# A change to a kernel

A Trainium2 kernel in Tile. Each change is traced through the code before it is run; then its result is given, and at the end why.

## The inputs

From the reference program:

~~~python
D_MODEL = 1024
BATCH = 1
SEQ = 512
DEPTH = 1
ATTN_HEADS = 8
ATTN_HEAD_DIM = 64
ATTN_WIDTH = ATTN_HEADS * ATTN_HEAD_DIM
KV_LATENT = 128
IDX_HEADS = 8
IDX_HEAD_DIM = 64
TOPK_MAX = 256
Q_BLOCK = 128
POOL_WINDOWS = (2, 4, 8, 16)
POOL_GROUP = 128
POOL_WIDTH = len(POOL_WINDOWS) * POOL_GROUP
N_EXPERTS = 32
TOP_K_EXPERTS = 4
D_FF = 1024
SWIGLU_LIMIT = 7.0
SWIGLU_ALPHA = 1.702
MOE_BLOCK = 128
DEEPNORM_ALPHA = (2.0 * DEPTH) ** 0.25
DEEPNORM_BETA = (8.0 * DEPTH) ** -0.25
LN_EPS = 1e-5
N_MOD = 6
IN_SIZES = (ATTN_WIDTH, KV_LATENT, IDX_HEADS * IDX_HEAD_DIM, IDX_HEAD_DIM, IDX_HEADS, POOL_WIDTH, 2 * D_MODEL)
IN_COLS = sum(IN_SIZES)
kernel_name = 'hybrid_dsa_pool_moe_deepnorm_block'
_drawn_inputs = setup_inputs
def setup_inputs(seed: int = 0) -> dict:
    key = jax.random.key(seed)
    ks = jax.random.split(key, 24)
    f32 = jnp.float32
    L, D, E, F, R = DEPTH, D_MODEL, N_EXPERTS, D_FF, KV_LATENT
    nrm = lambda k, shape, s: jax.random.normal(k, shape, f32) * s
    return {
        'x': nrm(ks[0], (BATCH, SEQ, D), 1.0),
        'c': nrm(ks[1], (BATCH, D), 1.0),
        'w_ada': nrm(ks[2], (L, D, N_MOD * D), 0.5 * D ** -0.5),
        'b_ada': nrm(ks[3], (L, N_MOD * D), 0.01),
        'w_in': nrm(ks[4], (L, D, IN_COLS), D ** -0.5),
        'kv_norm_g': 1.0 + nrm(ks[5], (L, R), 0.02),
        'w_uk': nrm(ks[6], (L, R, ATTN_HEADS, ATTN_HEAD_DIM), R ** -0.5),
        'w_uv': nrm(ks[7], (L, R, ATTN_HEADS, ATTN_HEAD_DIM), R ** -0.5),
        'w_pool_group': nrm(ks[8], (L, len(POOL_WINDOWS), POOL_GROUP, POOL_GROUP), POOL_GROUP ** -0.5),
        'pool_scale': 1.0 + nrm(ks[9], (L, POOL_WIDTH), 0.02),
        'w_branch_attn': nrm(ks[10], (L, ATTN_WIDTH, D), ATTN_WIDTH ** -0.5),
        'w_branch_pool': nrm(ks[11], (L, POOL_WIDTH, D), POOL_WIDTH ** -0.5),
        'w_out': nrm(ks[12], (L, D, D), D ** -0.5 * DEEPNORM_BETA),
        'ln1_g': 1.0 + nrm(ks[13], (L, D), 0.02),
        'ln1_b': nrm(ks[14], (L, D), 0.02),
        'w_router': nrm(ks[15], (L, D, E), D ** -0.5),
        'b_router': nrm(ks[16], (L, E), 0.01),
        'w_gate_up': nrm(ks[17], (L, E, D, 2 * F), D ** -0.5),
        'b_gate_up': nrm(ks[18], (L, E, 2 * F), 0.01),
        'w_down': nrm(ks[19], (L, E, F, D), F ** -0.5 * DEEPNORM_BETA),
        'b_down': nrm(ks[20], (L, E, D), 0.01),
        'ln2_g': 1.0 + nrm(ks[21], (L, D), 0.02),
        'ln2_b': nrm(ks[22], (L, D), 0.02),
    }
def setup_inputs(seed=0):
    import zlib
    import numpy as np
    out = dict(_drawn_inputs(seed))
    spreads = {}
    factors = {'b_ada': 5.966,
     'kv_norm_g': 34.57,
     'pool_scale': 119.619,
     'b_router': 22.889,
     'b_gate_up': 55.741,
     'b_down': 39.512,
     'ln2_g': 21.023,
     'ln2_b': 21.408}
    for name, (base, spread) in spreads.items():
        noise = np.random.default_rng([zlib.crc32(name.encode()), seed]).standard_normal(out[name].shape)
        drawn = base * np.exp(spread * noise) if base else spread * noise
        out[name] = __import__('jax').numpy.asarray(drawn.astype(out[name].dtype))
    for name, factor in factors.items():
        out[name] = (out[name] * factor).astype(out[name].dtype)
    return out
~~~

## The kernel

This version passes the check below. Parts that the changes do not touch are left out, as marked.

~~~python
from contextlib import ExitStack
from itertools import chain, cycle
import concourse.bass as bass
import concourse.tile as tile
from concourse import mybir
from concourse.masks import make_identity
from concourse._compat import with_exitstack
import concourse._compat as _compat
def _quiet(msg, *args, **kwargs):
    pass
_compat.warn_once_per_call_stack = _quiet
_compat.log.warn_once_per_call_stack = _quiet
bass.log.warn_once_per_call_stack = _quiet
F32 = mybir.dt.float32
FR = mybir.dt.float32r
BF = mybir.dt.bfloat16
I32 = mybir.dt.int32
AF = mybir.ActivationFunctionType
OP = mybir.AluOpType
AX = mybir.AxisListType
P = 128
S = 512
D = 1024
KD = D // P
NT = S // P
H = 8
HD = 64
R = 128
E = 32
FF = 1024
TOPK = 128
Q0, CK0, QI0, KI0, WI0, U0, G0 = 0, 512, 640, 1152, 1216, 1224, 1736
ALPHA = 2.0 ** 0.25
EPS = 1e-5
NEG = -3.0e38
TAKEN = -3.3e38
BIG = 1.0e30
LIMIT = 7.0
SWI = 1.702
# ... lines 40 to 46 stand in the diff
AT_ONCE = ("bias", "aT", "p_two", "p_all", "x_le", "p_cnt", "p_kc", "p_rank", "x_scr", "p_pick", "sl_v0", "sl_rd0", "sl_un", "sl_wr0", "xg", "p_mat", "perm_i")
LAST = ("wp", "usum", "relu", "dist", "wpg", "ckv", "bada")
KINDS = "NNNNNNNNTNNTNNWWWWWWWWWWWWNNNNNN"
FIRST = 1
TRIPLE, WIDE, NARROW = (tuple(j for j in range(E) if KINDS[j] == kind) for kind in "TWN")
RANKED = tuple(range(FIRST)) + TRIPLE + WIDE + NARROW[FIRST:]
@with_exitstack
def tile_hybrid_block(ctx, tc, x, c, w_ada, b_ada, w_in, kv_norm_g, w_uk, w_uv, w_pool_group,
                      pool_scale, w_branch_attn, w_branch_pool, w_out, ln1_g, ln1_b, w_router,
                      b_router, w_gate_up, b_gate_up, w_down, b_down, ln2_g, ln2_b, out):
    nc = tc.nc
    x2, out2 = x[0], out[0]
    w_ada, w_in = w_ada[0], w_in[0]
    w_gate_up, b_gate_up, w_down, b_down = w_gate_up[0], b_gate_up[0], w_down[0], b_down[0]
    psum = ctx.enter_context(tc.tile_pool(name="psum", bufs=1, space=bass.MemoryType.PSUM))
    consts = ctx.enter_context(tc.tile_pool(name="consts", bufs=1))
    stream = ctx.enter_context(tc.tile_pool(name="stream", bufs=1))
    dram = ctx.enter_context(tc.tile_pool(name="dram", bufs=1, space=bass.MemoryType.DRAM))
    keep = ctx.enter_context(tc.tile_pool(name="keep", bufs=1))
    front, wp_tags = ExitStack(), chain(("wp",) + PARTS + FIRST_PAIRS, cycle(("wp",) + PARTS))
    ft = front.enter_context(tc.tile_pool(name="front", bufs=1))
    ft_last = front.enter_context(tc.tile_pool(name="front_last", bufs=1))
    ctx.enter_context(tc.manual_schedule())
    def bank(tag, shape=None, dt=F32):
        bufs = {"a": 4, "b": 2, "c": 2}[tag]
        return psum.tile(shape or [P, 512], dt, name="ps_" + tag, tag=tag, bufs=bufs)
    def raw_tile(shape):
        return stream.tile(shape, F32, name="raw", tag="raw", bufs=RAW)
    def slot(shape, tag, dt=F32, bufs=1, name=None):
        pool = stream if tag in LASTING else ft_last if tag in LAST else ft
        return pool.tile(shape, dt, name=name or tag, tag=tag, bufs=bufs)
    def kept(shape, name, dt=F32, bufs=1):
        return keep.tile(shape, dt, name=name, tag=name, bufs=bufs)
    class Feed:
        def __init__(self):
            self.queue, self.tiles, self.inflight, self.marks, self.limit = [], {}, 0, set(), RAW
        def add(self, key, load, ring=True, after=None):
            self.queue.append((key, load, ring, after))
        def pump(self):
            while self.queue:
                key, load, ring, after = self.queue[0]
                if (ring and self.inflight >= self.limit) or (after is not None and after not in self.marks):
                    return
                self.queue.pop(0)
                self.tiles[key] = load()
                self.inflight += ring
        def done(self):
            self.inflight -= 1
            self.pump()
        def mark(self, name):
            self.marks.add(name)
            self.pump()
    class Weights:
        def __init__(self, at):
            self.at = at
        def gate_up(self, rows):
            def load(w, k):
                nc.sync.dma_start(w, self.matrix(w_gate_up)[k * P:(k + 1) * P, :])
            return [lambda w, k=k: load(w, k) for k in rows]
        def matrix(self, w):
            e = self.at()
            return w[e] if isinstance(e, int) else w[bass.ds(e, 1)].rearrange("o k n -> (o k) n")
        def down(self):
            def load(w, q):
                nc.sync.dma_start(w.rearrange("p (a n) -> p a n", a=2), self.matrix(w_down)[
                    q * 2 * P:(q + 1) * 2 * P, :].rearrange("(a p) n -> p a n", p=P))
            return [lambda w, q=q: load(w, q) for q in range(KD // 2)]
    moe = {}
    def expert_of(j):
        if j < FIRST:
            return lambda: j
        box = []
        def at():
            if not box:
                box.append(nc.values_load(moe["perm_i"][0:1, j:j + 1], engines=[mybir.EngineType.SP],
                                          min_val=0, max_val=E - 1))
            return box[0]
        return at
    def phases_of():
        order, late = [], None
        for j in range(E):
            if j in TRIPLE + (FIRST, E - 1):
                order += [late, ("G", j)]
            else:
                order += [("G", j)] + ([late] if late else [])
            late = ("D", j)
        return order + [late]
    def sources_of(order):
        w = [Weights(expert_of(j)) for j in range(E)]
        return [(f, KINDS[j]) for kind, j in order
                for f in (w[j].gate_up(range(KD)) if kind == "G" else w[j].down())]
    class Stream:
        def __init__(self, sources, slots, early=()):
            self.sources, self.slots, self.early = list(sources), list(slots), list(early)
            self.queue, self.held, self.parts, self.count, self.spent = [], [], 0, 0, None
            self.split_from = min(i for i, (_, kind) in enumerate(self.sources) if kind != "N")
        def load(self, more):
            for _ in range(more):
                if not self.sources:
                    return
                slot_of = self.slots[0]
                if slot_of in self.early and self.count > self.split_from - AHEAD - 2:
                    self.slots.pop(0)
                    continue
                w = slot_of()
                self.slots.append(self.slots.pop(0))
                src, kind = self.sources.pop(0)
                src(w)
                self.count += 1
                chunk = {"w": w, "whole": kind == "N", "kept": kind == "T", "done": False}
                self.queue.append(chunk)
                self.held.append(chunk)
        def release(self, chunk):
            chunk["done"] = True
            while self.held and self.held[0]["done"]:
                self.held.pop(0)
                self.load(1)
        def unsplit(self):
            return [c for c in self.queue[:AHEAD + 1] if not c["whole"] and "lo" not in c]
        def halve(self, n):
            n = min(n, AHEAD + 1 - sum("hi" in c for c in self.queue))
            for c in [c for c in self.unsplit() if "hi" not in c][:max(n, 0)]:
                c["hi"] = part_tile("w_hi")
                nc.scalar.activation(c["hi"], c["w"], AF.Copy)
        def fetch(self):
            if not self.unsplit() or self.parts > AHEAD:
                return
            c = self.unsplit()[0]
            if "hi" not in c:
                self.halve(1)
            c["lo"] = part_tile("w_lo")
            nc.vector.tensor_sub(c["lo"], c["w"], c["hi"].bitcast(F32))
            self.parts += 1
            if not c["kept"]:
                self.release(c)
        def next(self, ahead=AHEAD):
            if self.spent is not None:
                self.release(self.spent)
                self.spent = None
            while self.parts < ahead + 1 and self.unsplit():
                self.fetch()
            c = self.queue.pop(0)
            if not c["whole"]:
                self.parts -= 1
            if not c["done"]:
                self.spent = c
            return c
    def raw_slot(shape=(P, 2048), dt=F32, name="raw"):
        return raw_tile(list(shape))
# ... lines 196 to 202 stand in the diff
    ring_slots, late_slots, last_slot = [raw_slot] * RAW, [slot_at(tag) for tag in LATE], slot_at("x_1")
    early_slots = [slot_at(tag) for tag in EARLY + PARTS]
    feed, ada_feed = Feed(), Feed()
    ones = consts.tile([P, 1], F32, name="ones")
    nc.vector.memset(ones, 1.0)
    warm = slot([P, 1], "warm")
    nc.scalar.activation(warm, ones, AF.Sigmoid)
    cp = slot([12, P], "cp")
    nc.scalar.dma_start(cp[0:8], c.rearrange("b (k p) -> (b k) p", p=P))
    nc.scalar.dma_start(cp[8:12], pool_scale.rearrange("b (k p) -> (b k) p", p=P))
    bada = slot([12, 512], "bada")
    nc.scalar.dma_start(bada, b_ada.rearrange("b (n q) -> (b n) q", q=512))
    def loader(shape, *parts, tile_of=raw_tile, eng=nc.sync):
        def load():
            w = tile_of(shape)
            for view, src in parts:
                eng.dma_start(view(w), src)
            return w
        return load
    whole = lambda w: w
    w_in_v = w_in.rearrange("(k p) n -> p k n", p=P)
    wba = w_branch_attn[0].rearrange("(k p) n -> p k n", p=P)
    wbp = w_branch_pool[0].rearrange("(k p) n -> p k n", p=P)
    wo = w_out[0].rearrange("(k p) n -> p k n", p=P)
    def ada_src(n, k):
        return w_ada[k * P:(k + 1) * P, n * 2048:(n + 1) * 2048]
    w_ada_v = w_ada[:, 0:2048].rearrange("(k p) (i o n) -> p k i o n", p=P, i=2, o=4)
    def add_ada1(o):
        for q in range(2):
            feed.add(("ada1", o, q), loader([P, 4, 2, 256], *[
                (lambda w, i=i: w[:, :, i], w_ada_v[:, 4 * q:4 * q + 4, i, o, :]) for i in range(2)]))
    x_two = [kept([P, 2, D], f"x_{o}") for o in range(2)]
    x_t = [x_two[t // 2][:, t % 2] for t in range(NT)]
    def load_x(o):
        cs = slice(o * 256, (o + 1) * 256)
        for i in range(2):
            nc.sync.dma_start(x_two[i][:, :, cs], x2[2 * i * P:(2 * i + 2) * P, cs].rearrange("(t p) n -> p t n", p=P))
    ADA_SLOTS, ADA_AFTER = ("X", "Y", "X", "Y", "X", "X", "X", "X"), (-1, -1, 0, 1, 2, 4, 5, 6)
    def add_ada(g):
        for j in range(2):
            ada_feed.add(("ada2", g, j), loader([P, 2048], (whole, ada_src(1 + g // 4, 2 * (g % 4) + j)), tile_of=lambda sh, tag={
                "X": ("C3", "D1"), "Y": ("B2", "B3")}[ADA_SLOTS[g]][j]: slot(sh, tag, name="ada2"), eng=nc.gpsimd),
                     ring=False, after=("ada2", ADA_AFTER[g]))
    for g in range(8):
        add_ada(g)
    def add_cols(key, col, width=256):
        feed.add(key, loader([P, KD, width], (whole, w_in_v[:, :, col:col + width])))
    add_cols("ki", KI0, HD + H)
    for o, cols in enumerate(((("qi", 0), QI0), (("qi", 1), QI0 + 256), ("ckv", CK0, R), None)):
        feed.add(("x", o), lambda o=o: load_x(o), ring=False)
        add_ada1(o)
        if cols:
            add_cols(*cols)
    small = {}
    def small_loads(*rows):
        def load():
            for name, shape, tag, src in rows:
                small[name] = slot(shape, tag, name=name)
                nc.sync.dma_start(small[name], src)
        return load
    feed.add("small", small_loads(("kvg", [P, R], "kvg", kv_norm_g.to_broadcast([P, R])),
                                  ("wuk", [P, 512], "u", w_uk[0].rearrange("r h d -> r (h d)")),
                                  ("wpg", [P, 4, P], "wpg", w_pool_group[0].rearrange("g c d -> c g d"))),
             ring=False)
    add_cols(("q", 0), Q0)
    add_cols(("q", 1), Q0 + 256)
    add_cols(("u", 0), U0)
    add_cols(("u", 1), U0 + 256)
    for g in range(4):
        add_cols(("g", 4 + g), G0 + (4 + g) * 256)
        if g % 2 == 0:
            feed.add(("bp", g // 2), loader([P, 4, 512], (whole, wbp[:, :, g * 256:g * 256 + 512])))
# ... lines 275 to 286 left out
    dist = slot([P, S], "dist")
    nc.gpsimd.iota(dist, pattern=[[1, S]], base=-(S - P), channel_multiplier=-1,
# ... lines 289 to 297 left out
    nc.vector.tensor_scalar(negm, dist[:, S - P:], 0.0, NEG, op0=OP.is_gt, op1=OP.mult)
    before = slot([P, P], "before", BF)
    nc.vector.tensor_scalar(before, dist[:, S - P:], 0.0, None, op0=OP.is_gt)
# ... lines 301 to 309 left out
    slots = consts.tile([P, P], BF, name="slots")
    nc.vector.tensor_scalar(slots, dist[:, S - P:], row, 1.0, op0=OP.add, op1=OP.add)
# ... lines 312 to 326 left out
    nc.vector.tensor_scalar(spare, row, float(S), None, op0=OP.add)
    exps = consts.tile([P, E], F32, name="exps")
    nc.gpsimd.iota(exps, pattern=[[1, E]], base=0, channel_multiplier=0, allow_small_or_imprecise_dtypes=True)
    pick_e = consts.tile([P, E], FR, name="pick_e")
# ... lines 331 to 340 left out
    nc.vector.tensor_scalar(fixed, row32, float(FIRST), float(S * E * 2), op0=OP.is_lt, op1=OP.mult)
    pick8 = consts.tile([40, 8], F32, name="pick8")
    nc.vector.tensor_reduce(pick8, ident[0:40, 0:40].rearrange("p (i b) -> p b i", b=8), axis=AX.X, op=OP.add)
    acc_rows = dram.tile([S + P, D], F32, name="acc_rows")
    mod_parts = dram.tile([4, 8, 512], F32, name="mod_parts")
    h2_rows = dram.tile([S, D], F32, name="h2_rows")
    ps = bank("c")
# ... lines 348 to 361 left out
    acc = slot([P, 4, 2, 256], "C0", name="acc")
    mod1 = slot([P, 4, 2, 2], "mod1")
    xT = slot([P, 4, S], "B1", name="xT")
    hv = slot([P, 4, S], "B0", name="hv")
    h_hi = [slot([P, 4, S], f"A{i}", FR, name="h_hi") for i in range(2)]
    h_lo = [slot([P, 4, S], f"A{i + 2}", FR, name="h_lo") for i in range(2)]
# ... lines 368 to 384 left out
        ps = bank("c", [P, 2, 2])
# ... lines 386 to 392 left out
        ps = bank("c")
# ... lines 394 to 401 left out
    def split(raw, view, width, eng=nc.vector):
        pair = slot([P, 2, KD, width], next(wp_tags), FR, name="wp")
# ... lines 404 to 409 left out
    def add_units(key, n=2):
        for j in range(n):
            units.append((key, split, lambda w, j=j: w[:, :, j * P:(j + 1) * P], P, j == n - 1))
    def add_wide(key, j):
        units.append((key, split, lambda w: w[:, :, j * 256:(j + 1) * 256], 256, j == 1))
    for g in range(2):
        add_units(("qi", g))
    units.append(("ckv", split, whole, R, True))
# ... lines 418 to 428 left out
    pairs = []
    def one_pair():
        key, f, view, width, last = units.pop(0)
        raw = feed.tiles[key]
        if width == 256:
            v = view(raw)
            pair = slot([P, 2, 4, 256], next(wp_tags), FR, name="wp")
# ... lines 436 to 441 left out
        pairs.append(pair)
    def fill_pairs():
        while len(pairs) < 3 and units:
            one_pair()
    def next_pair():
        fill_pairs()
        return pairs.pop(0)
    def proj_part(ps, w, ks):
        last = KD - 1
        for part, h in ((0, hh), (1, hh), (0, hl)):
            for k in ks:
                nc.tensor.matmul(ps, w[:, part, k, :], h(k), start=(k == part == 0 and h is hh), stop=(k == last and h is hl))
    def proj():
        w = next_pair()
        ps = bank("a")
# ... lines 457 to 461 left out
    begun = [0] * 6
    def prepare(o):
# ... lines 464 to 469 left out
        while len(pairs) < min(3 + 2 * o, 6):
            one_pair()
    prepare(0)
    for o, at in enumerate((3, 4, 5, 6)):
        for i, w in enumerate(list(pairs)):
            if i == at:
                prepare(o + 1)
            proj_part(outs[i], w, range(begun[i], 2 * o + 2))
            begun[i] = 2 * o + 2
        if o == 0:
            prepare(1)
    pairs.clear()
# ... lines 482 to 484 left out
        ps, w = bank("c"), [ada_feed.tiles["ada2", g, j] for j in range(2)]
# ... lines 486 to 496 left out
    nc.vector.tensor_scalar(dsel[0], dist[:, S - P:], 0.0, -BIG, op0=OP.is_gt, op1=OP.mult)
    nc.vector.tensor_add(dsel[0], dsel[0], dist[:, S - P:])
    relu = slot([P, 2, S], "relu")
    def score_pair(b, j):
        n, dm = (b + 1) * P, dsel[b]
        ps = [bank("b") for _ in range(2)]
# ... lines 503 to 518 left out
    def top_round(b, r):
# ... lines 520 to 523 left out
        if r == TOPK // 8 - 1:
            nc.vector.tensor_scalar(dm, dm, TAKEN, BIG, op0=OP.is_equal, op1=OP.mult)
            nc.vector.scalar_tensor_tensor(dm, dm, -BIG, dist[:, S - n:], op0=OP.add, op1=OP.add)
        return 2 * (n / 960 + 0.07)
    def drain(budget):
        cost = 0.0
        if pair_q:
            b, j = pair_q.pop(0)
# ... lines 532 to 534 left out
        while top_q and cost < budget:
            cost += top_round(*top_q.pop(0))
    BUDGET, STEP_BUDGET = 3.6, 3.0
    kiT = slot([P, S], "kiT")
    wiT = slot([HD + H, S], "pooled", name="wiT")
    qiT = slot([P, 4, S], "C1", name="qiT")
# ... lines 541 to 547 left out
    nc.gpsimd.dma_start(acc_rows[S:, :], zero)
    wi = slot([P, NT, H], "wi")
    ckv = slot([P, NT, R], "ckv")
    ckvT = slot([P, S], "ckvT")
    ssum = slot([P, NT], "ssum")
    sq = hv[:, 0, 0:R]
    nc.scalar.copy(ckvT, firsts[5])
    ps = bank("b", [P, NT, H])
    for t in range(NT):
        nc.tensor.transpose(ps[:, t, :], wiT[HD:, t * P:(t + 1) * P], ident[HD:HD + H, HD:HD + H])
    nc.vector.tensor_copy(wi, ps)
    pair_q.extend((b, j) for b in (3, 2, 1) for j in range(4))
    def normal_ckv():
        ps = bank("c", [P, NT, R])
        for t in range(NT):
            nc.tensor.transpose(ps[:, t, :], ckvT[:, t * P:(t + 1) * P], ident)
        for t in range(NT):
            nc.scalar.activation(sq, ps[:, t, :], AF.Square, accum_out=ssum[:, t:t + 1])
        nc.vector.tensor_scalar(ssum, ssum, 1.0 / R, EPS, op0=OP.mult, op1=OP.add)
        nc.scalar.activation(ssum, ssum, AF.Sqrt)
        nc.vector.reciprocal(ssum, ssum)
        for t in range(NT):
            nc.vector.scalar_tensor_tensor(ckv[:, t, :], ps[:, t, :], ssum[:, t:t + 1], small["kvg"],
                                           op0=OP.mult, op1=OP.mult)
    qT = slot([P, 4, S], "C0", name="qT")
    wukT = slot([P, 4, P], "bada", name="wukT")
    for j in range(4):
        nc.scalar.copy(qT[:, j, :], proj())
        if j == 0:
            normal_ckv()
        if j == 1:
            ps = bank("c")
            for t in range(NT):
                nc.tensor.transpose(ps[:, t * P:(t + 1) * P], ckv[:, t, :], ident)
            nc.scalar.copy(ckvT, ps)
        if j == 2:
            ps = bank("c")
            for i in range(4):
                nc.tensor.transpose(ps[:, i * P:(i + 1) * P], small["wuk"][:, i * P:(i + 1) * P], ident)
            nc.scalar.mul(wukT, ps.rearrange("p (j r) -> p j r", j=4), HD ** -0.5)
        if j % 2:
            ada_group()
        drain(BUDGET)
    yp = [slot([P, 4, S], tag, FR, name="yp") for tag in ("B0", "B1")]
    up, us = slot([P, PAD + S], "u"), slot([P, 2, PAD + S], "usum")
    nc.gpsimd.memset(up[:, 0:PAD], 0.0)
    nc.gpsimd.memset(us[:, :, 0:PAD], 0.0)
    def pool_window(g, ps):
        win = 2 << g
        nc.scalar.copy(up[:, PAD:], ps)
        cur, step, i = up, 1, 0
        while step < win:
            nxt = us[:, i % 2]
            nc.vector.tensor_add(nxt[:, PAD:], cur[:, PAD:], cur[:, PAD - step:PAD + S - step])
            cur, step, i = nxt, step * 2, i + 1
        pooled = slot([P, S], "pooled")
        cnt = slot([P, 16], "cnt")
        nc.vector.scalar_tensor_tensor(pooled, cur[:, PAD:], 1.0 / win, up[:, PAD:], op0=OP.mult, op1=OP.subtract)
        nc.vector.tensor_scalar(cnt, inv_n, float(win), None, op0=OP.min)
        nc.vector.reciprocal(cnt, cnt)
        nc.vector.tensor_mul(cnt, cnt, cur[:, PAD:PAD + 16])
        nc.vector.tensor_sub(pooled[:, 0:16], cnt, up[:, PAD:PAD + 16])
        return g, pooled
    def pool_linear(g, pooled):
        o = bank("c")
        nc.tensor.matmul(o, small["wpg"][:, g, :], pooled, start=True, stop=True)
        sc = cpT[:, 8 + g:9 + g]
        nc.scalar.activation(yp[0][:, g, :], o, AF.Copy, scale=sc)
        nc.vector.scalar_tensor_tensor(yp[1][:, g, :], o, sc, yp[0][:, g, :].bitcast(F32),
                                       op0=OP.mult, op1=OP.subtract)
    late = None
    for g in range(4):
        ps = proj()
        if late:
            pool_linear(*late)
        late = pool_window(g, ps)
        if g % 2 == 0:
# ... lines 625 to 637 stand in the diff
            n = 2 * g + i
            nc.scalar.activation(yb[n // 4][:, n % 4, :], proj(), AF.Sigmoid)
            if late:
                pool_linear(*late)
                late = None
            if i == 0:
                ada_group()
                if g == 3:
                    late_loads()
            drain(2.6)
        w = next_pair()
        for i in range(2):
            n = 2 * g + i
            v = yb[n // 4][:, n % 4, :]
            nc.vector.tensor_mul(v, branch(w, i, yp), v)
            drain(0.6)
    def selected(b):
        while any(v[0] == b for v in pair_q + top_q):
            drain(0.1)
    ga = [slot([P, 4, S], tag, name="ga") for tag in ("C3", "D1")]
    def ga_tile(n):
        nc.scalar.copy(ga[n // 4][:, n % 4, :], proj())
    ya_raw = slot([P, 4, S], "C1", name="ya_raw")
    units_at = [(b, g) for b in (3, 0, 2, 1) for g in range(2)]
    ql = [slot([P, 4, P], tag, name="ql") for tag in ("kiT", "pooled")]
    pT = slot([P, 2, 512], "usum", name="pT")
    oT = slot([P, 2, 512], "relu", name="oT")
    state = {}
    def queries(b):
        qs = slice(b * P, (b + 1) * P)
        for i in range(2):
            hp = slice(i * HD, (i + 1) * HD)
            ps = bank("b", [P, 4, P])
            for j in range(4):
                nc.tensor.matmul(ps[:, j, :], wukT[hp, j, :], qT[hp, j, qs], start=True, stop=True)
            (nc.scalar.copy if i else nc.vector.tensor_copy)(ql[i], ps)
    def logits(u):
        b, g = units_at[u]
        n = (b + 1) * P
        lg = slot([P, 4, S], f"B{u % 2}", name="lg")
        mx = slot([P, 4], "mx", bufs=2)
        sm = slot([P, 4], "sm", bufs=2)
        for i in range(4):
            h = 4 * g + i
            ps = bank("a")
            nc.tensor.matmul(ps[:, 0:n], ql[h % 2][:, h // 2, :], ckvT[:, 0:n], start=True, stop=True)
            nc.vector.scalar_tensor_tensor(lg[:, i, 0:n], dsel[b], 2.0 ** -(h + 1), ps[:, 0:n],
                                           op0=OP.mult, op1=OP.add)
        state[u] = lg, mx, sm
    def exponentials(u):
        lg, mx, sm = state[u]
        n = (units_at[u][0] + 1) * P
        nc.vector.tensor_reduce(mx, lg[:, :, 0:n], axis=AX.X, op=OP.max, negate=True)
        for i in range(4):
            nc.scalar.activation(lg[:, i, 0:n], lg[:, i, 0:n], AF.Exp, bias=mx[:, i:i + 1],
                                 accum_out=sm[:, i:i + 1])
    def weights(u):
        b, g = units_at[u]
        n = (b + 1) * P
        lg, _, sm = state[u]
        nc.vector.reciprocal(sm, sm)
        for i in range(4):
            nc.vector.tensor_scalar(lg[:, i, 0:n], lg[:, i, 0:n], sm[:, i:i + 1], None, op0=OP.mult)
    def outputs(u):
        b, g = units_at[u]
        lg = state[u][0]
        o_ps = bank("b")
        def turn(s):
            ps = bank("c")
            for i in range(4):
                nc.tensor.transpose(ps[:, i * P:(i + 1) * P], lg[:, i, s * P:(s + 1) * P], ident)
            (nc.vector.tensor_copy if s % 2 else nc.scalar.copy)(pT[:, s % 2], ps)
        turn(0)
        for s in range(b + 1):
            if s < b:
                turn(s + 1)
            nc.tensor.matmul(o_ps, ckv[:, s, :], pT[:, s % 2], start=(s == 0), stop=(s == b))
        nc.scalar.copy(oT[:, u % 2], o_ps)
    def values(u):
        b, g = units_at[u]
        ps = bank("b", [P, 2, P])
        for i in range(4):
            h = 4 * g + i
            nc.tensor.matmul(ps[(h % 2) * HD:(h % 2 + 1) * HD, i // 2, :], small["wuv"][:, h * HD:(h + 1) * HD],
                             oT[:, u % 2, i * P:(i + 1) * P], start=True, stop=True)
        nc.scalar.copy(ya_raw[:, 2 * g:2 * g + 2, b * P:(b + 1) * P], ps)
    def later_rows(v):
        nc.sync.dma_start(v[0:32], mod_parts.rearrange("i b q -> (i b) q"))
        nc.sync.dma_start(v[32:40], b_ada[:, 2 * D:].rearrange("b (n q) -> (b n) q", q=512))
        return v
    def mod_row(rows, r):
        ps = bank("c")
        nc.tensor.matmul(ps, pick8[:, r:r + 1].to_broadcast([40, P]), rows, start=True, stop=True)
        return ps
    queries(3)
    selected(3)
    logits(0)
    exponentials(0)
    ga_tile(0)
    for u in range(1, 8):
        if units_at[u][1] == 0:
            queries(units_at[u][0])
            selected(units_at[u][0])
        weights(u - 1)
        logits(u)
        outputs(u - 1)
        exponentials(u)
        drain(STEP_BUDGET)
# ... lines 746 to 761 stand in the diff
    g1 = [slot([P, 512], tag, name="gate1") for tag in ("u", "ckvT")]
    nc.gpsimd.dma_start(a2, ln1_g.to_broadcast([P, D]))
    nc.gpsimd.dma_start(b2, ln1_b.to_broadcast([P, D]))
    ln1_cols = slot([P, 2, KD], "inv_n", name="ln1_cols")
    for i, v in enumerate((ln1_g, ln1_b)):
        nc.gpsimd.dma_start(ln1_cols[:, i], v.rearrange("o (k p) -> p (o k)", p=P))
    a1 = [slot([P, 512], tag, name="a1") for tag in ("dist", "wpg")]
    b1 = [slot([P, 512], tag, name="b1") for tag in ("ckv", "bada")]
    for o in range(2):
        for v, src in ((a1[o], ln1_g), (b1[o], ln1_b)):
            nc.sync.dma_start(v, src[:, o * 512:(o + 1) * 512].to_broadcast([P, 512]))
    def residual(t, *engines):
        for o, eng in zip(range(2), engines or (nc.gpsimd, nc.gpsimd)):
            v = x_t[t][:, o * 512:(o + 1) * 512]
            eng.tensor_mul(v, v, a1[o])
            eng.tensor_add(v, v, b1[o])
    def keep_rows(t):
        nc.gpsimd.dma_start(acc_rows[t * P:(t + 1) * P, :], x_t[t])
    def fill_rows(r):
        cs = slice((r % 2) * 512, (r % 2 + 1) * 512)
        ps = mod_row(prows, r)
        if r < 2:
            nc.scalar.copy(g1[r], ps)
        elif r < 4:
            nc.vector.tensor_add(b2[:, cs], b2[:, cs], ps)
        else:
# ... lines 788 to 794 stand in the diff
        nc.vector.tensor_sub(lo, raw, hi.bitcast(F32))
        feed.done()
        return hi, lo
    mix = [slot([P, 4, S], f"A{i}", FR, name="mix") for i in range(4)]
    def mixed(n, part):
        return mix[2 * part + n // 4][:, n % 4, :]
    def mix_parts(n, m):
        nc.scalar.activation(mixed(n, 0), m, AF.Copy)
# ... lines 803 to 811 stand in the diff
        if prev:
            mix_parts(*prev)
        prev = n, m
        if n == 1:
            wop.append(wo_pair(0))
        if n == 5:
            wop.append(wo_pair(1))
        if n >= 2:
            fill_rows((0, 1, 4, 5, 2, 3)[n - 2])
    mix_parts(*prev)
    for g in (2, 3):
        wop.append(wo_pair(g))
    for v in a1 + b1:
        nc.gpsimd.tensor_scalar(v, v, ALPHA, None, op0=OP.mult)
    phases = phases_of()
    ws = Stream(sources_of(phases), ring_slots + early_slots[4:] + early_slots[:4] + late_slots, early_slots)
    ws.load(RAW + 2)
    def scales(st):
        return scale_of(*spread_of(st))
    def spread_of(st):
        mv = kept([P, 2], "ln_mv", bufs=2)
        rs = kept([P, 2], "ln_rs", bufs=2)
        nc.vector.bn_aggr(mv, st)
        nc.scalar.activation(rs[:, 0:1], mv[:, 1:2], AF.Sqrt, bias=eps)
        return mv, rs
    def scale_of(mv, rs):
        nc.vector.reciprocal(rs[:, 0:1], rs[:, 0:1])
        nc.vector.scalar_tensor_tensor(rs[:, 1:2], mv[:, 0:1], -1.0, rs[:, 0:1], op0=OP.mult, op1=OP.mult)
        return rs
    mask = kept([P, NT, E], "mask")
    gate = kept([P, NT, E], "gate")
    top = slot([P, NT, 8], "top")
    pick = slot([P, NT, 8], "pick")
    nc.gpsimd.memset(pick, -NEG)
    mask_b = kept([P, NT, E], "mask_b", BF)
    w_rt = [slot([P, KD, E], f"dsel{i + 1}", name="w_rt") for i in range(2)]
    rt_rows = slot([P, 2, E], "dsel0", name="rt_rows")
    moved = slot([P, 2, D], "wp", name="moved")
    v_T, h2 = moved[:, 0].rearrange("p (k t) -> p k t", t=P), moved[:, 1]
    def router_weights():
        ps = bank("b", [P, 4, 8])
        for k in range(4):
            nc.tensor.matmul(ps[:, k], prows[:, k * P:(k + 1) * P], pick8, start=True, stop=True)
        cols = slot([P, 2, KD], "cnt", name="rt_cols")
        shift, scale = (ps[:, :, r:r + 2].rearrange("p k h -> p h k") for r in (2, 4))
        for i in range(2):
            c = cols[:, i].rearrange("p (h k) -> p h k", h=2)
            nc.vector.scalar_tensor_tensor(c, scale, 1.0, ln1_cols[:, i].rearrange("p (h k) -> p h k", h=2),
                                           op0=OP.add, op1=OP.mult)
            if i:
                nc.vector.tensor_add(c, c, shift)
            nc.vector.tensor_tensor(w_rt[i], small["wrt"], cols[:, i].rearrange("p (k o) -> p k o", o=1).to_broadcast(
                [P, KD, E]), op=OP.mult)
        ps = bank("b", [P, 2, KD * E])
        for i in range(2):
            nc.tensor.matmul(ps[:, i], ones.to_broadcast([P, P]), w_rt[i].rearrange("p k e -> p (k e)"),
                             start=True, stop=True)
            nc.vector.tensor_reduce(rt_rows[:, i], ps[:, i].rearrange("p (k e) -> p e k", e=E), axis=AX.X, op=OP.add)
        nc.vector.tensor_add(rt_rows[:, 1], rt_rows[:, 1], small["brt"])
    def turn_v(t, h):
        ps = bank("c", [P, 4, P])
        for k in range(4):
            nc.tensor.transpose(ps[:, k], x_t[t][:, (4 * h + k) * P:(4 * h + k + 1) * P], ident)
        nc.scalar.copy(v_T[:, 4 * h:4 * h + 4], ps)
    def route(t):
        ps = bank("b", [P, E])
        for k in range(KD):
            nc.tensor.matmul(ps, v_T[:, k], w_rt[0][:, k, :], start=(k == 0), stop=(k == KD - 1))
        return ps
    def choose(t, ps, rs):
        rl = gate[:, t, :]
        nc.vector.scalar_tensor_tensor(mask[:, t, :], rt_rows[:, 0], rs[:, 1:2], rt_rows[:, 1], op0=OP.mult, op1=OP.add)
        nc.vector.scalar_tensor_tensor(rl, ps, rs[:, 0:1], mask[:, t, :], op0=OP.mult, op1=OP.add)
# ... lines 885 to 899 left out
        ps, (hi, lo), ts = bank("a", [P, 256]), wop[g], slice(t * P, (t + 1) * P)
# ... lines 901 to 979 left out
        at = [i for i in range(len(flags) + 1) if (i > 0 and flags[i - 1]) != (i < len(flags) and flags[i])]
# ... lines 981 to 992 left out
    def batch(keys, col_of, aux_of, kind="", narrow=()):
# ... lines 994 to 1007 left out
        return [lambda i=i: ohs.append(slots_of(col_of(i), narrow=narrow[i])) for i in range(n)] + [finish]
# ... lines 1009 to 1025 left out
    def half_T(src, pair, i):
        ps = []
        def turn():
            ps.append(bank("c", [P, 4, P]))
            for k in range(4):
                nc.tensor.transpose(ps[0][:, k, :], src[:, k * P:(k + 1) * P], ident)
        def parts():
            ks = slice(4 * i, 4 * i + 4)
            if len(pair.shape) == 3:
                nc.scalar.copy(pair[:, ks], ps[0])
                return
            nc.scalar.activation(pair[:, 0, ks, :], ps[0], AF.Copy)
            nc.vector.tensor_sub(pair[:, 1, ks, :], ps[0], pair[:, 0, ks, :].bitcast(F32))
        return [turn, parts]
    def act_pair(other=False, narrow=False):
        shape, dt = ([P, 4, P], F32) if narrow else ([P, 2, KD, P], FR)
# ... lines 1042 to 1044 left out
    def turned(xg, narrow=False, second=False):
# ... lines 1046 to 1048 left out
        pair = mt([P, 2, KD, P], "xT", FR, bufs=2)
# ... lines 1050 to 1069 left out
    def pick_halves(j):
        halves_pick[j] = mt([P, P], "pick_n", FR, bufs=3)
# ... lines 1072 to 1077 left out
    def bias_gu(ps, narrow=False):
# ... lines 1079 to 1081 left out
    def bias_dn(ps, narrow=False):
# ... lines 1083 to 1086 left out
    def products_up(pss, xTs, ws, sel, sel_halves, hooks, bias_last=False):
        wide = [len(ps) == 4 for ps in pss]
        def biases():
            for ps, w in zip(pss, wide):
# ... lines 1091 to 1093 left out
        for k in range(KD):
            chunk = ws.next()
            for ps, xT, w in zip(pss, xTs, wide):
# ... lines 1097 to 1101 left out
    def swiglu(ps, eng=nc.gpsimd):
        act = []
        for i in range(len(ps) // 2):
# ... lines 1105 to 1111 left out
            act.append(l)
# ... lines 1113 to 1116 left out
    def products_down(pss, aTs, ws, sel, sel_halves, hooks):
        wide = [len(ps) == 2 for ps in pss]
        for ps, w in zip(pss, wide):
            add_bias(bias_dn(ps, not w), sel if w else sel_halves, True)
        for q in range(KD // 2):
            chunk = ws.next()
            for ps, aT, w in zip(pss, aTs, wide):
# ... lines 1124 to 1126 left out
        for ps, gt, wr in zip(pss, gts, wrs):
# ... lines 1128 to 1144 left out
    bias, bias_in = mt([P, FF + 512], "bias", FR), mt([P, FF + 512], "aT", name="bias_in")
# ... lines 1146 to 1156 left out
        ps = bank("c", [P, E + 1])
# ... lines 1158 to 1164 left out
    def rank(ps):
        key, cnt, kc, rk = mt([P, E], "x_le"), mt([P, E], "p_cnt"), mt([P, 1], "p_kc"), mt([P, 1], "p_rank")
        nc.vector.scalar_tensor_tensor(key, ps[:, 0:E], float(E), exps, op0=OP.mult, op1=OP.subtract)
        nc.vector.tensor_scalar(key[:, 0:FIRST], exps[:, 0:FIRST], -1.0, float(S * E * 2), op0=OP.mult, op1=OP.add)
# ... lines 1169 to 1173 left out
        moe["pick"] = mt([P, E], "p_pick", FR)
# ... lines 1175 to 1181 left out
        ps = bank("c", [P, E])
# ... lines 1183 to 1186 left out
    def turn_lists():
        turn = []
        for i, v in enumerate((pos1, gate)):
            ps = bank("c", [P, P])
            nc.tensor.transpose(ps, v.rearrange("p t e -> p (t e)"), ident)
            turn.append(mt([P, P], "sw_s", bufs=2, name="p_T"))
# ... lines 1193 to 1195 left out
        ps = bank("c", [P, 2, P])
# ... lines 1197 to 1225 left out
    def extra(kind, jt):
# ... lines 1227 to 1232 left out
        def lists_of():
# ... lines 1234 to 1255 left out
            sl = mt([P, 1], kind + "sl", FR)
# ... lines 1257 to 1261 left out
    ps = bank("c", [P, 1, 3])
# ... lines 1263 to 1288 left out
        ps = bank("c", [P, 1, 3])
# ... lines 1290 to 1293 left out
    prows, gate2 = later_rows(mt([40, 512], "y", bufs=2, name="prows")), mt([P, D], "gate2")
    def second_gate():
        for i in range(2):
            nc.scalar.copy(gate2[:, i * 512:(i + 1) * 512], mod_row(prows, 6 + i))
    hooks = {ph: {} for ph in phases + [("S", j) for j in range(FIRST)]}
    def hook(ph, k, f):
        hooks[ph].setdefault(k, []).append(f)
# ... lines 1301 to 1303 left out
    def gather():
        while more_units and len(gathered) < 2 and more_units[0] in lists:
            u = more_units.pop(0)
            gathered[u] = tokens(lists[u][0], is_narrow(units[u]))
    def turn_steps(unit):
        fs, narrow = [], is_narrow(unit)
        def begin():
            xTs[unit], steps = turned(gathered.pop(units.index(unit)), narrow, unit[1] > 0)
            fs.extend(steps)
            fs.pop(0)()
        return [begin] + [lambda: fs.pop(0)() for _ in range(1 if narrow else 3)]
    def act_steps(unit):
        fs, narrow = [], is_narrow(unit)
        def begin():
            aTs[unit] = act_pair(unit[1] > 0 or unit[0] + 1 in TRIPLE + (FIRST, E - 1), narrow)
            for i in range(1 if narrow else 2):
                fs.extend(half_T(acts[unit][i], aTs[unit], i))
            fs.pop(0)()
        return [begin] + [lambda: fs.pop(0)() for _ in range(1 if narrow else 3)]
    def spread(ph, ks, steps):
        for i, f in enumerate(steps):
            hook(ph, ks[i * len(ks) // len(steps)], f)
    for i, (kind, j) in enumerate(phases):
        if kind == "G":
            if j:
                hook(("G", j), 0, gather)
            if j + 1 < E:
                spread(*((("S", j), (0,)) if j < FIRST else (("G", j), (4, 5, 5, 6))),
# ... lines 1332 to 1345 left out
        at = max(j - 3, 0)
# ... lines 1347 to 1361 left out
        ps = bank("c", [P, NT, P], BF)
# ... lines 1363 to 1366 left out
    for ph in phases:
        kind, j = ph
        last, us = j == E - 1, units_of(j)
        if kind == "G":
            pss = [[bank("b" if b else "a") for _ in range(2 if is_narrow((j, b)) else 4)] for _, b in us]
            products_up(pss, [xTs.pop(u) for u in us], ws, picked(j), halves_pick.get(j), hooks[ph], j == 0)
# ... lines 1373 to 1376 left out
            run(hooks.get(("S", j), {}), 0)
            continue
        _, wr, gt = zip(*[lists[units.index(u)] for u in us])
# ... lines 1380 to 1391 left out
        pss = [[bank("a" if b else "b") for _ in range(1 if is_narrow((j, b)) else 2)] for _, b in us]
        products_down(pss, [aTs.pop(u) for u in us], ws, picked(j), halves_pick.get(j), hooks[ph])
# ... lines 1394 to 1424 left out
    def second_norm():
        ps = [[bank(tag) for _ in range(2)] for tag in ("a", "c", "a", "b")]
# ... lines 1427 to 1436 left out
        spread.append(statistics(ps[2]))
        normal(1, ps[1], spread[1])
        finished(0, (g, g), (v, v))
        spread.append(statistics(ps[3]))
# ... lines 1441 to 1451 left out
    with tc.For_i(0, n_more, 1):
# ... lines 1453 to 1461 left out
        _, wr, gt = lists["l"]
        ps = [bank("a") for _ in range(4)]
# ... lines 1464 to 1468 left out
        ps = [bank("b") for _ in range(2)]
# ... lines 1470 to 1478 left out
def kernel(**inputs):
# ... lines 1480 to 1484 left out
    for name in _INS:
        a = np.ascontiguousarray(inputs[name])
        arrays[f"in_{name}_dram"] = a
        args.append(nc.dram_tensor(f"in_{name}_dram", a.shape, mybir.dt.from_np(a.dtype),
                                   kind="ExternalInput").ap())
    for i, (shape, dtype) in enumerate(_OUTS):
        args.append(nc.dram_tensor(f"out_{i}_dram", shape, mybir.dt.from_np(np.dtype(dtype)),
# ... lines 1492 to 1496 left out
~~~

## The check

Each version is built for the chip and then run in the instruction-level simulator with its race detector on. The run must end, and the outputs must be finite and agree with the reference within bounds. A version can fail by a data race, a semaphore race, a deadlock, NaN or inf, wrong values, a read of memory that it has not written, or a refusal by the build. The simulator fills memory that was never written with NaN and refuses most reads of bytes that still belong to an earlier tile. Tile gives a tile its slot at its first write; tiles of one tag take their slots in the order in which the code first writes them, while other ready work may be reordered; a deadlock over slots is found when the kernel is built.

## Change 1, to the kernel above

~~~diff
--- before.py
+++ after.py
@@ -40,7 +40,7 @@
 PAD = 16
 NB = 4
 RAW, AHEAD = 4, 2
-EARLY, LATE = ("C0", "C1", "C3", "B2"), ("A0", "A1", "A2", "A3")
+EARLY, LATE = ("B1", "C1", "C3", "B2"), ("A0", "A1", "A2", "A3")
 PARTS = ("w_hi", "w_lo")
 FIRST_PAIRS = ("C3", "D1", "B2")
 LASTING = EARLY + LATE + PARTS
@@ -196,7 +196,7 @@
     def slot_at(tag):
         return lambda shape=(P, 2048), dt=F32, name="raw2": (keep if tag == "x_1" else stream if tag in LASTING else mp).tile(
             list(shape), dt, name=name, tag=tag, bufs=1)
-    part_tags, part_turn = {"w_hi": ("C0", "C1", "w_hi"), "w_lo": ("C3", "B2", "w_lo")}, {"w_hi": 0, "w_lo": 0}
+    part_tags, part_turn = {"w_hi": ("B1", "C1", "w_hi"), "w_lo": ("C3", "B2", "w_lo")}, {"w_hi": 0, "w_lo": 0}
     def part_tile(kind):
         part_turn[kind] += 1
         return slot_at(part_tags[kind][part_turn[kind] % 3])(dt=FR, name=kind)
@@ -625,13 +625,15 @@
             ada_group()
         drain(1.5)
     yb = [slot([P, 4, S], f"B{2 + i}", name="yb") for i in range(2)]
-    def branch(w, i, v):
-        ps = bank("a")
+    def branch_part(ps, w, i, v, ks):
         cs = slice(i * P, (i + 1) * P)
-        for k in range(4):
+        for k in ks:
             nc.tensor.matmul(ps, w[:, 0, k, cs], v[0][:, k, :], start=(k == 0), stop=False)
             nc.tensor.matmul(ps, w[:, 0, k, cs], v[1][:, k, :], start=False, stop=False)
             nc.tensor.matmul(ps, w[:, 1, k, cs], v[0][:, k, :], start=False, stop=(k == 3))
+    def branch(w, i, v):
+        ps = bank("a")
+        branch_part(ps, w, i, v, range(4))
         return ps
     for g in range(4):
         for i in range(2):
@@ -746,16 +748,26 @@
         if u < 7:
             ga_tile(u)
         values(u - 1)
-    prows = later_rows(slot([40, 512], "dsel3", name="prows"))
-    weights(7)
-    outputs(7)
-    values(7)
-    ga_tile(7)
-    ya = [slot([P, 4, S], f"B{i}", FR, name="ya") for i in range(2)]
-    for o in range(2):
+    ya = [slot([P, 4, S], tag, FR, name="ya") for tag in ("B0", "C0")]
+    def ya_parts(o):
         v = ya_raw[:, 2 * o:2 * o + 2, :]
         nc.scalar.activation(ya[0][:, 2 * o:2 * o + 2, :], v, AF.Copy)
         nc.vector.tensor_sub(ya[1][:, 2 * o:2 * o + 2, :], v, ya[0][:, 2 * o:2 * o + 2, :].bitcast(F32))
+    prows = later_rows(slot([40, 512], "dsel3", name="prows"))
+    weights(7)
+    ya_parts(0)
+    ga_tile(7)
+    outputs(7)
+    fill_pairs()
+    begun, wide = [], [pairs.pop(0) for _ in range(2)]
+    def begin(w):
+        for i in range(2):
+            begun.append(bank("a"))
+            branch_part(begun[-1], w, i, ya, range(2))
+    begin(wide[0])
+    values(7)
+    ya_parts(1)
+    begin(wide[1])
     for o in range(2):
         nc.scalar.activation(ga[o], ga[o], AF.Sigmoid)
     a2, b2 = (slot([P, D], tag, name=name) for tag, name in (("usum", "a2"), ("relu", "b2")))
@@ -788,7 +800,7 @@
             nc.vector.scalar_tensor_tensor(a2[:, cs], ps, 1.0, a2[:, cs], op0=OP.add, op1=OP.mult)
             nc.vector.scalar_tensor_tensor(b2[:, cs], ps, 1.0, b2[:, cs], op0=OP.add, op1=OP.mult)
     def wo_pair(g):
-        tags = (("C0", "C1"), ("C3", "B2"), ("D1", "B3"), ("B0", "B1"))[g]
+        tags = (("B1", "C1"), ("C3", "B2"), ("D1", "B3"), ("B0", "C0"))[g]
         hi, lo = (slot([P, KD, 256], tag, FR, name="wo") for tag in tags)
         raw = feed.tiles["wo", g]
         nc.scalar.activation(hi, raw, AF.Copy)
@@ -803,9 +815,13 @@
         nc.vector.tensor_sub(mixed(n, 1), m, mixed(n, 0).bitcast(F32))
     wop, prev = [], None
     for n in range(KD):
-        if n % 2 == 0:
-            w = next_pair()
-        ps = branch(w, n % 2, ya)
+        if n < 4:
+            ps = begun[n]
+            branch_part(ps, wide[n // 2], n % 2, ya, range(2, 4))
+        else:
+            if n % 2 == 0:
+                w = next_pair()
+            ps = branch(w, n % 2, ya)
         m = slot([P, S], ("pooled", "kiT")[n % 2], name="m")
         nc.vector.tensor_mul(m, ps, ga[n // 4][:, n % 4, :])
         nc.gpsimd.tensor_add(m, m, yb[n // 4][:, n % 4, :])
~~~

### Trace

1. Hunks in order.
 - `EARLY` swaps `C0` for `B1`, so `LASTING` does too: tag `B1` moves to pool `stream`, and `C0` moves to `ft`.
 - `part_tags["w_hi"]` takes `B1` for `C0`.
 - `branch` is cut into `branch_part(ps, w, i, v, ks)` plus a wrapper.
 - The attention tail: `ya` goes to tags `B0`, `C0`; `ya_parts(o)` is new; `ga_tile(7)` comes before `outputs(7)`; `fill_pairs()` and two pops are added; `begin` opens four `a` banks.
 - `wo_pair` uses (`B1`,`C1`) for g=0 and (`B0`,`C0`) for g=3.
 - The loop over `n` finishes the begun banks for n<4.

2. Space and pool membership. The printed `C0` tiles are `acc` [P,4,2,256] and `qT` [P,4,512], both 8192 bytes per partition. The printed `B1` tiles are `xT`, `yp[1]` and `lg`, [P,4,S] = 8192 bytes. `raw2` is (P,2048), 8192 bytes, and `wo` [P,KD,256] is 8192 bytes. The swap keeps `stream` and `ft` at their sizes. `slot_at("B1")` tests `tag in LASTING`, which is now true, and `slot(...,"B1")` tests the same set, so both name one tag in one pool. A `C0` request through `slot_at` would go to `mp`, but both printed lists that named it were changed. Left-out lines could name either tag; they cannot be judged.

3. `branch_part` for the pooled branch. With `range(4)` the matmuls come in the same order: start at k=0 on the first, stop at k=3 on the third. Results are as before.

4. Is `ya_raw[:, 0:2]` complete when `ya_parts(0)` reads it? `values(u)` writes `ya_raw[:, 2 * g:2 * g + 2, b * P:(b + 1) * P]`. `units_at` is (3,0),(3,1),(0,0),(0,1),(2,0),(2,1),(1,0),(1,1). The g=0 units are u=0,2,4,6. The loop body at u=7 ends with `values(u - 1)`, that is `values(6)`, b=1. All four blocks of planes 0 and 1 are therefore written. Planes 2 and 3 still lack u=7, and `ya_parts(1)` stands after `values(7)`. No unwritten byte is read.

5. Are slots `B0` and `C0` free when `ya_parts(0)` writes them? `B0` last held `lg` of u=6, whose last readers are the transposes in `outputs(6)`, issued in trip 7. `C0` last held `qT`; `queries(b)` reads it, and the last call is `queries(1)` at u=6, so nothing later reads it. `lg` of u=7 sits in `B1`, which `ya` no longer uses. That matters because `outputs(7)` now follows `ya_parts(0)`: with `ya[1]` still in `B1`, its first write would have needed the release by a later `outputs(7)`. The tag change removes that wait.

6. Pairs by hand. After `ga_tile(6)` the list is [ga7, ba0]. `ga_tile(7)` fills ba1 and pops ga7, leaving [ba0, ba1]. `fill_pairs()` adds ba2. Tags cycle over three, so ba2 takes ga7's slot; the ga7 matmuls were issued in `ga_tile(7)`, before it. Two pops leave `pairs` = [ba2], with ba0 and ba1 in `wide`. At n=4 `next_pair` makes ba3 in ba0's slot. The second-half matmuls on ba0 were issued at n=0 and n=1, so the slot frees without needing anything later. At n=6 the pop gives ba3. Four wide pairs serve eight columns.

7. Feed keys: does `feed.tiles[key]` exist for ba2 at the earlier point? Before the change the same fill came from `next_pair` at n=0, and no `feed.done` or `mark` lies between the old and new places in the printed lines. The count of completed ring tiles is the same, so the key is present. The ba3 split moves from n=2 to n=4, after `wo_pair(0)` at n=1. `wo_pair(0)`'s `done` may issue a further load into `raw`. That load would wait on the SP queue for `wo_pair(0)`'s own split, whose needs are earlier reads of `B1` and `C1` and an already loaded raw tile. Nothing there depends on the waiting load. `wo_pair(1)` at n=5 comes after ba3's split in any case. The queue order of the wo loads is in left-out lines.

8. PSUM. `begin(wide[0])` takes two `a` banks and `begin(wide[1])` two more: all four. Earlier `a` users are `logits(7)`, whose four banks are read by its own vector adds, and `ga_tile(6)`, `ga_tile(7)`, read by `nc.scalar.copy`. All those readers are issued before the first begin. Does anything ask for a fifth `a` while the four are open? `outputs(7)` uses `b` and `c`, `values(7)` uses `b`, `mod_row` uses `c`, and `wo_pair` uses none. At n=4 `branch` asks for `a`; `tensor_mul(m, ps, ...)` at n=0 has read `begun[0]`. No hold-and-wait.

9. Accumulation across the gap. k=0 starts, k=1 continues, then k=2,3 continue at n. The Trainium skill's PSUM page says a `first_mm` matmul clears `has_written` over its bank and written quadrants only. The four groups lie in four banks, so no start clears another's bits. Vector and scalar reads in between do not touch the bits. The index: `begun` order is (w0,0),(w0,1),(w1,0),(w1,1), matching `begun[n]`, `wide[n // 2]`, `n % 2`. The order of addition per column is unchanged.

10. Operands of `begin`: `branch_part(..., ya, range(2))` reads `ya[0]` and `ya[1]` planes 0 and 1, written by `ya_parts(0)`. Planes 2 and 3 are read in the loop after `ya_parts(1)`. Tile draws an edge to each writer. Dtypes are `FR` on both sides, as in the old `ya`.

11. Names. `begun` was `[0] * 6`, but its last printed use is in the early projection loop, before the rebinding. `wide` inside `products_up` and `products_down` is local, and so is the later `begin` inside `turn_steps` and `act_steps`. No clash.

12. `wo_pair(0)` at n=1 writes `B1` (last reader `outputs(7)`) and `C1` (`ya_raw`, last reader `ya_parts(1)`), both issued. `wo_pair(3)` after the loop writes `B0`, `C0` over `ya`, whose last reader is n=7. The expert stream's early slots start with `B1`; `ws.load(RAW + 2)` covers four raw slots and `w_hi`, `w_lo` only, so `B1` is loaded later, behind the pair g=0, as `C0` was.

13. Reused small tags: `a2` in `usum` over `pT`, `b2` in `relu` over `oT`, `a1`/`b1` in `ckv`, and `g1` in `ckvT` are all written after `outputs(7)` and `values(7)`. The sigmoid on `ga` still follows `ga_tile(7)`.

14. Weighing: no fault met. The riskiest new access is `ya_parts(0)` writing `C0` and reading half of `ya_raw` before unit 7 ends. It is closed by `queries(units_at[u][0])` at u=6 as the last `qT` reader and by `values(u - 1)` at u=7. The remaining doubt is a left-out use of `C0` or `B1`. The forecast is a pass.

Verdict before the run: it passes the check (chance of passing: 88 in 100).

### Result

The version passed the check.

## Why change 1 passed

A near version deadlocked:

~~~text
DeadlockException: Deadlock detected!
Tile raw_2389 (needed by I-2390, InstDMACopy from kernel.py::219) is waiting for a slot of tag 'raw' (without tag= or offset=, a tile's tag is its name) of pool 'stream' (bufs=4); all of that tag's slots are held by raw_1780, raw_1982, raw_2148, raw_2339.
Tile wp_2386 (needed by I-2387, InstActivation from kernel.py::436) is waiting for a slot of tag 'w_hi' of pool 'stream' (bufs=1); all of that tag's slots are held by wp_2242.
If the tiles on a line above must be live at the same time, raise bufs= for their tag or give some of them another tag.
  line 1508, in kernel: with tile.TileContext(nc) as tc:
~~~

From that version to this one:

~~~diff
--- before.py
+++ after.py
@@ -759,5 +759,6 @@
     ga_tile(7)
     outputs(7)
-    begun, wide = [], [next_pair() for _ in range(2)]
+    fill_pairs()
+    begun, wide = [], [pairs.pop(0) for _ in range(2)]
     def begin(w):
         for i in range(2):
~~~

The easiest place to break is the early taking of two wide pairs. In the near version this was `[next_pair() for _ in range(2)]`, and each `next_pair` runs `fill_pairs` up to three pairs before it pops. With two pairs waiting after `ga_tile(7)`, the first call makes a third and pops the first. The second call then makes a fourth.

Pair tags cycle over `("wp",) + PARTS`, three tags of one slot each, so the fourth pair wants the first pair's slot. That slot frees only after the matmuls of `branch_part`, and all of those stand later in the code.

The message shows it: `wp_2386`, needed by I-2387, waits for `w_hi`, held by `wp_2242`. These are likely the fourth and the first wide pair. The `raw_2389` line is likely a consequence, since the split that would free a raw slot is stuck.

Here one `fill_pairs()` stops at three, and `pairs.pop(0)` pops without filling. The fourth pair comes from `next_pair()` at n=4, after `branch_part(ps, wide[n // 2], n % 2, ya, range(2, 4))` has finished the first pair at n=0 and n=1.

The message and the check fit this rule: a tile deadlocks when its slot can be freed only by later code that itself cannot run until that tile has its slot. Here the last matmuls on the first pair read planes that `ya_parts(1)` writes, and its scalar activation stands in the code behind the waiting InstActivation.

On a chip. No chip run of this version is shown, and a pass in the simulator leaves that open.

The trace in hindsight. Step 6 decided it: three pairs made, two popped, and the fourth made at n=4 in the first pair's slot after its last matmuls. The near run's `w_hi` line supports that three-tag count. Step 14 ranks the `ya_parts(0)` access as riskiest, though the near version broke at the pair count that step 6 had closed.

No step's conclusion about this version is false here. Step 13 is wrong in details: only `b1[0]` takes `ckv`, while `a1` takes `dist` and `wpg` and `b1[1]` takes `bada`, and only `g1[1]` takes `ckvT`, while `g1[0]` takes `u`; all of them are still written after `values(7)`.

Step 6 rests on the order of the left-out `units` entries, and step 7 on the left-out load order; the pass settles both for the build and the simulator. Step 2's doubt over left-out tag uses is settled likewise. Step 8's bank count held in that run. The wait that step 5 describes for the old `ya` tag was not run.

To carry over. When a change takes several prefetched tiles before using any, count how many each fetch call allocates against the slots in the tag cycle, and check that the next allocation stands after the last use of the tile whose slot it takes.
